# A change to a kernel

A Trainium2 kernel in raw Bass. Each change is traced through the code before it is run; then its result is given, and at the end why.

## The inputs

From the reference program:

~~~python
D_MODEL = 1024
BATCH = 1
SEQ = 512
DEPTH = 4
DEC_BATCH = 1
DEC_SEQ = 32
PAST_LEN = 256
CHUNK = 64
EPS = 1e-6
NEG_INF = -1e30
MIXER_PATTERN = ('gla', 'band_attn', 'rglru')
GLA_HEADS = 4
GLA_DK = D_MODEL // 2 // GLA_HEADS
GLA_DV = D_MODEL // GLA_HEADS
GLA_GATE_RANK = 16
GLA_GATE_TAU = 16.0
GLA_IN = 2 * GLA_HEADS * GLA_DK + 2 * GLA_HEADS * GLA_DV
ATT_HEADS = 16
ATT_DH = D_MODEL // ATT_HEADS
ATT_PREV_CHUNKS = 8
ATT_BAND = ATT_PREV_CHUNKS * CHUNK
ATT_MAX_REL = 128
LRU_WIDTH = ((4 * D_MODEL // 3 + 255) // 256) * 256
LRU_BLOCKS = 16
LRU_BLOCK = LRU_WIDTH // LRU_BLOCKS
CONV_WIDTH = 4
LRU_C = 8.0
D_FF = ((8 * D_MODEL // 3 + 255) // 256) * 256
kernel_name = 'hybrid_streaming_encoder_step'
~~~

The reference program's inputs, by name, type and shape:

~~~text
x_prompt: float32 [1, 512, 1024]
x_sample: float32 [1, 32, 1024]
state_l0_gla: float32 [1, 4, 128, 256]
cache_l1_k: float32 [1, 256, 16, 64]
cache_l1_v: float32 [1, 256, 16, 64]
state_l2_h: float32 [1, 1536]
state_l2_conv: float32 [1, 3, 1536]
state_l3_gla: float32 [1, 4, 128, 256]
l0_norm_mix: float32 [1024]
l0_gla_w_in: float32 [1024, 3072]
l0_gla_w_gate_a: float32 [1024, 16]
l0_gla_w_gate_b: float32 [16, 512]
l0_gla_b_gate: float32 [512]
l0_gla_head_norm: float32 [256]
l0_gla_w_out: float32 [1024, 1024]
l0_norm_ffn: float32 [1024]
l0_ffn_w_in: float32 [1024, 5632]
l0_ffn_w_out: float32 [2816, 1024]
l1_norm_mix: float32 [1024]
l1_att_w_qkv: float32 [1024, 3072]
l1_att_rel_bias: float32 [16, 257]
l1_att_w_out: float32 [1024, 1024]
l1_norm_ffn: float32 [1024]
l1_ffn_w_in: float32 [1024, 5632]
l1_ffn_w_out: float32 [2816, 1024]
l2_norm_mix: float32 [1024]
l2_lru_w_in: float32 [1024, 3072]
l2_lru_conv_w: float32 [4, 1536]
l2_lru_conv_b: float32 [1536]
l2_lru_w_rgate: float32 [16, 96, 96]
l2_lru_b_rgate: float32 [1536]
l2_lru_w_igate: float32 [16, 96, 96]
l2_lru_b_igate: float32 [1536]
l2_lru_lambda: float32 [1536]
l2_lru_w_out: float32 [1536, 1024]
l2_norm_ffn: float32 [1024]
l2_ffn_w_in: float32 [1024, 5632]
l2_ffn_w_out: float32 [2816, 1024]
l3_norm_mix: float32 [1024]
l3_gla_w_in: float32 [1024, 3072]
l3_gla_w_gate_a: float32 [1024, 16]
l3_gla_w_gate_b: float32 [16, 512]
l3_gla_b_gate: float32 [512]
l3_gla_head_norm: float32 [256]
l3_gla_w_out: float32 [1024, 1024]
l3_norm_ffn: float32 [1024]
l3_ffn_w_in: float32 [1024, 5632]
l3_ffn_w_out: float32 [2816, 1024]
final_norm: float32 [1024]
~~~

## The kernel

This version passes the check below. Parts that the changes do not touch are left out, as marked.

~~~python
from contextlib import ExitStack
import concourse.bass as bass
from concourse import mybir
F32 = mybir.dt.float32
F32R = mybir.dt.float32r
U32 = mybir.dt.uint32
ALU = mybir.AluOpType
ACT = mybir.ActivationFunctionType
AX = mybir.AxisListType
ds = bass.ds
P = 128
D_MODEL, SEQ, DEC_SEQ, PAST = 1024, 512, 32, 256
TOK = SEQ + DEC_SEQ
HALF = TOK // 2
XT = D_MODEL // P
# ... lines 16 to 37 left out
LRU_W, LRU_BLK, CONV_W, LRU_C = 1536, 96, 4, 8.0
# ... lines 39 to 69 left out
FT = D_FF // P
FH = FT // 2
KMAX = 12
KQ = XT // 2
UP_PAIRS = ("CCSSSSSSSSS", "SSSSSSSSSSS")
# ... lines 75 to 80 stand in the diff
         ("l0_gla_head_norm", VT), ("l3_gla_head_norm", VT)]
VEC_B = [("l2_lru_conv_b", LT), ("l2_lru_b_rgate", LT), ("l2_lru_b_igate", LT), ("l2_lru_lambda", LT),
# ... lines 83 to 85 left out
    at, out = 0, {}
# ... lines 87 to 97 left out
    at, base = 0, {}
# ... lines 99 to 106 left out
def up_plan(layers):
    number, buffer, h_count, n = {}, {}, {}, 0
    for i in range(layers):
        for hf in range(2):
            run = 0
            for u, kind in enumerate(up_kinds(i, hf, layers)):
                h_count[i, hf, u] = max(h_count.values(), default=0) + (kind == "S")
                run = run + 1 if kind == "S" else 0
# ... lines 115 to 120 stand in the diff
    s_no, s_buf, h_no = up_plan(layers)
    b_no = {at: n for n, at in enumerate(at for at in s_no if s_buf[at] == "B")}
# ... lines 123 to 130 left out
    last = layers - 1
    ctx = ExitStack()
    with ctx:
        def sb(name, shape, dt=F32, c=ctx):
            return c.enter_context(nc.sbuf_tensor(name, shape, dt))
# ... lines 136 to 142 stand in the diff
        w_his, w_los = sb("w_hi", [P, 2 * KMAX + KQ, P], F32R), sb("w_lo", [P, 2 * KMAX + KQ, P], F32R)
        w_hi, w_lo = ([t[:, s * (KMAX + KQ):s * (KMAX + KQ) + KMAX, :] for s in range(2)] for t in (w_his, w_los))
        ident = sb("ident", [P, P])
# ... lines 146 to 156 left out
        rstd = sb("rstd", [P, TOK])
# ... lines 158 to 173 left out
        def make_ffn(a):
            with ExitStack() as c:
                sb("ffn_front0", [P, FH - 4, TOK], F32, c)
# ... lines 177 to 185 stand in the diff
        def make_gla(a):
            b = {n: a("gla_" + n, [P, TOK]) for n in
# ... lines 188 to 200 left out
                b["on"] = sb("gla_on", [P, XT, TOK], F32, c)
# ... lines 202 to 230 left out
        ST, FF, GL, AT, LR, EN = (with_region(m) for m in
                                  (make_start, make_ffn, make_gla, make_att, make_lru, make_end))
        slot = [ctx.enter_context(nc.psum_tensor(f"slot{s}", [P, 2, 512], F32)) for s in range(2)]
        aux = [ctx.enter_context(nc.psum_tensor(f"aux{i}", [P, 2, 512], F32)) for i in range(2)]
        A0, A1, A2, A3 = (aux[i // 2][:, i % 2, :] for i in range(4))
        def halves(ap):
            return ap.rearrange("p (a n) -> p a n", a=2)
        def one(t, m, cols=slice(0, TOK), rows=slice(0, P)):
            return t[rows, ds(m, 1), cols].rearrange("p a n -> p (a n)")
# ... lines 240 to 246 left out
        s_raw = [sem(f"raw_in{s}") for s in range(2)]
        s_mid, s_bm = sem("gla_mid"), sem("gla_b_from_mid")
        s_hi, s_lo, s_mm, s_free = sem("w_hi"), sem("w_lo"), sem("block_done"), sem("block_read")
        s_xt, s_x0, s_xhi, s_xlo = sem("x_turned"), sem("x_start"), sem("xg_hi"), sem("xg_lo")
        s_xsq, s_xad, s_sq = sem("x_square"), sem("square_added"), sem("squares_summed")
        s_st1, s_rms, s_inv, s_st2, s_rstd = (sem(n) for n in ("mean_mm", "rms", "inv_rms", "inv_spread", "inv_ready"))
# ... lines 253 to 260 stand in the diff
        s_asm = sem("gla_sample_scores")
        s_gbh, s_gbl = (sem("gla_" + n) for n in ("gate_b_then_low_hi", "gate_b_then_low_lo"))
        s_at0, s_sin, s_sout, s_hst, s_hrt, s_hn, s_on, s_yv, s_yhi, s_ylo = (sem("gla_" + n) for n in (
# ... lines 264 to 275 left out
        s_lyv, s_lyhi, s_lylo, s_tlm, s_tlr, s_tlo, s_le, s_l = (sem("lru_" + n) for n in (
            "y", "y_hi", "y_lo", "tail_turned", "tail_rows", "tail_out", "lam_exp", "lam"))
        s_xf, s_ym, s_ye, s_yd, s_ya, s_yo = (sem(n) for n in (
# ... lines 279 to 285 stand in the diff
        END_BANKS = ((A3, A2), (A0, A1))
        END_PARTS = ((slice(2 * P, TOK), (2, 3, QT)), (slice(0, 2 * P), (0, 1)))
# ... lines 288 to 318 left out
        def norm_after(i, what):
            if what == "mix_out":
                return f"l{i}_norm_ffn"
            return f"l{i + 1}_norm_mix" if i < last else "final_norm"
        def norm_no(i, name):
            if name == "mix_out":
                return stat_of[i, "ffn"]
            return stat_of[i + 1, "mix"] if i < last else stat_of["final"]
        def next_k(i, name):
            if name == "down0" and up_kinds(i, 1, layers)[0] == "S":
                return "seven"
            n = ORDER.index(name) + 1
            if n < len(ORDER):
                return {"mix_out": MIX_OUT_K[MIXERS[i]], "up0": XT, "down0": FH, "up1": XT, "down1": FH}[ORDER[n]]
            if i == last:
                return None
            return "low" if MIXERS[i + 1] == "gla" else XT
        def split_tiles(i, name):
# ... lines 337 to 346 stand in the diff
            return t[:, at:at + KQ, :].rearrange("p k n -> p (k n)")
        def tiles8(t, at):
            return t[:, at:at + 2 * KQ, :].rearrange("p (a k) n -> p a (k n)", k=KQ)
        def tiles_apart(t, at):
            return t[:, at:at + 3 * KQ, :].rearrange("p (a k) n -> p a (k n)", k=KQ)[:, 0:3:2, :]
        def one4(t, q):
            return t[:, :, ds(q, 1), :].rearrange("p a k n -> p a (k n)")
        def w_raw(at):
            if s_buf[at] == "B":
                return FF["raw_b"], 0, KQ
            return (raws, 0, KMAX) if pair_at(*at) % 2 == 0 else (raws, KMAX, 0)
# ... lines 358 to 360 left out
        def raw_apart(at):
            r, _, rest = w_raw(at)
            return tiles_apart(r, rest)
# ... lines 364 to 372 left out
        def low_part(par, n, tiles=None):
# ... lines 374 to 380 left out
        def _(sp):
# ... lines 382 to 409 left out
            def load(b, par, src, kt, free=None):
                if not (isinstance(b, int) and b < 2):
                    sp.wait_ge(*(free or (s_lo, b - 1)))
                sp.dma_start(raw[par][:, 0:kt, :], src).then_inc(s_raw[par], 16)
# ... lines 414 to 428 left out
            for i in range(layers):
# ... lines 430 to 532 left out
                for hf in range(2):
# ... lines 534 to 549 left out
                    def down_load(m2, free=None):
                        for j in range(2):
                            load(b0 + m2 * 2 + j, (b0 + j) % 2,
# ... lines 553 to 560 stand in the diff
            sp.wait_ge(s_ya, 1)
            sp.dma_start(y_rows[:, 3:4, :], EN["rows"][:, 3:4, :]).then_inc(s_yo, 16)
# ... lines 563 to 568 left out
        def _(act):
# ... lines 570 to 582 left out
            def xg_split(m, norm):
                act.activation(one(xg_hi, m), one(x, m), ACT.Copy, scale=gain(norm, m)).then_inc(s_xhi, 1)
# ... lines 585 to 647 left out
            def decay_abs():
# ... lines 649 to 652 left out
                act.activation(lam_t[0][:, :], lam_t[0][:, :], ACT.Exp, scale=-1.0).then_inc(s_le, 1)
            def gla(i, b0):
                gl = gla_no[i]
                def gate(h):
# ... lines 657 to 666 stand in the diff
                    act.wait_ge(s_bm, q + 1)
                    act.wait_ge(s_qe, q)
# ... lines 669 to 980 left out
            def project_out(i, name, b0, kt):
# ... lines 982 to 1005 left out
                else:
                    with act.Fori(1, XT // 2 - 1) as m2:
                        two(m2, kt)
                two(XT // 2 - 1, next_k(i, name))
# ... lines 1010 to 1016 stand in the diff
                if s_buf[at] == "B":
                    act.wait_ge(s_rawb, 48 * (b_no[at] + 1))
# ... lines 1019 to 1021 left out
            def hi_sums(at, b, prev):
                act.wait_ge(s_ws, 3 * s_no[at] + 1)
                act.wait_ge(s_mm, b - 1)
                act.activation(tiles8(w_his, w_slots(b % 2)[0]), tiles8(FF["s"], 0), ACT.Copy).then_inc(s_wh, 1)
            def hi_a11(at, b, prev):
                raw_landed(at, b)
                if prev == "S":
                    act.wait_ge(s_pr, 4 * s_no[at] - 2)
                else:
                    act.wait_ge(s_mm, b)
                act.activation(tiles4(w_his, w_slots(b % 2)[4]), raw4(at, 1), ACT.Copy).then_inc(s_wh, 1)
            def hi_more_sums(at, b, prev):
                act.wait_ge(s_ws, 3 * s_no[at] + 3)
                if prev == "S":
                    act.wait_ge(s_pr, 4 * s_no[at] - 1)
                else:
                    act.wait_ge(s_mm, b - 1)
# ... lines 1039 to 1056 stand in the diff
                else:
                    act.wait_ge(s_free, pair_at(i, hf, u) + 1)
                act.activation(FF["g"], FF["g"], ACT.Silu).then_inc(s_sg, 1)
            def h_high(i, hf, u, kinds):
                if kinds[u] == "S":
                    act.wait_ge(s_h, h_no[i, hf, u])
                else:
                    act.wait_ge(s_free, pair_at(i, hf, u) + 2)
                act.activation(one(FF["h_hi"], u), FF["u"], ACT.Copy).then_inc(s_hhi, 1)
# ... lines 1066 to 1079 stand in the diff
                    silu(i, hf, u, kinds)
                h_high(i, hf, u, kinds)
# ... lines 1082 to 1120 left out
            for i in range(layers):
# ... lines 1122 to 1124 left out
                for hf in range(2):
                    b0, q0, kinds = base[i, f"up{hf}"], (2 * i + hf) * FH, up_kinds(i, hf, layers)
                    for u in range(FH):
                        up_window(i, hf, u, kinds)
# ... lines 1129 to 1136 stand in the diff
                act.wait_ge(s_ea, c + 1)
                act.wait_ge(s_xad, XT - 3 + (XT - 2) * n)
                act.activation(sq_x[1][:, cols], one(x, XT - 1, cols), ACT.Square).then_inc(s_esq, 1)
                act.wait_ge(s_ym, XT - 2)
                act.activation(EN["xf"][1][:, cols], one(x, XT - 1, cols), ACT.Copy,
                               scale=gain("final_norm", XT - 1)).then_inc(s_exf, 1)
# ... lines 1143 to 1153 left out
        def _(dve):
# ... lines 1155 to 1172 left out
            def last_square(k):
                dve.wait_ge(s_xsq, XT * k)
                dve.wait_ge(s_xad, (XT - 2) * k)
                dve.tensor_tensor(sq_sum[:, :], sq_sum[:, :], sq_x[(XT - 1) % 2][:, :], ALU.add).then_inc(s_sq, 1)
            def xg_split(m, norm, u):
                dve.wait_ge(s_xhi, u + 1)
                dve.scalar_tensor_tensor(one(xg_lo, m), one(x, m), gain(norm, m), one(xg_hi, m).bitcast(F32),
                                         ALU.mult, ALU.subtract).then_inc(s_xlo, 1)
# ... lines 1181 to 1363 left out
                    dve.scalar_tensor_tensor(GL["on"][:, 2 * h + j, :], GL["o"][:, j, :], vec_a[:, hn + j:hn + j + 1],
                                             GL["inv"][:, :], ALU.mult, ALU.mult).then_inc(s_on, 1)
# ... lines 1366 to 1419 left out
                dve.tensor_tensor(GL["low"][mid, :], GL["low_in"][mid, :], GL["low"][mid, :].bitcast(F32),
                                  ALU.subtract).then_inc(s_gbl, 1)
# ... lines 1422 to 1644 left out
                def add(n):
                    m = LRU_OUT[n][0]
                    dve.wait_ge(s_mm, out + n + 1)
                    dve.tensor_tensor(halves(one(x, m)), slot[(out + n) % 2][:, :, 0:HALF], halves(one(x, m)),
                                      ALU.add).then_inc(s_free, 1)
# ... lines 1650 to 1696 left out
            def project_out(i, name, b0, kt):
# ... lines 1698 to 1726 left out
                two(XT // 2 - 1, next_k(i, name))
            raw_off = [0, 0]
# ... lines 1729 to 1735 stand in the diff
                if s_buf[at] == "B":
                    dve.wait_ge(s_rawb, 48 * (b_no[at] + 1))
# ... lines 1738 to 1740 left out
            def w_sums(at, b):
                (r, first, rest), s, n, to = w_raw(at), FF["s"], 3 * s_no[at], sum_at(b % 2)
                raw_landed(at, b)
                dve.tensor_tensor(tiles8(s, to[0]), tiles8(r, rest), tiles4(r, first).unsqueeze(1).broadcast_to([P, 2, KQ * P]),
                                  ALU.add).then_inc(s_ws, 1)
                dve.wait_ge(s_ws, n + 1)
                dve.tensor_tensor(tiles4(s, to[2]), tiles4(s, to[0]), raw4(at, 1), ALU.add).then_inc(s_ws, 1)
                dve.wait_ge(s_ws, n + 2)
                dve.tensor_tensor(tiles4(s, to[3]), tiles4(s, to[2]), raw4(at, 2), ALU.add).then_inc(s_ws, 1)
            def lo_sums(at, b):
                to = w_slots(b % 2)[0]
                dve.wait_ge(s_wh, 3 * s_no[at] + 1)
                dve.tensor_tensor(tiles8(w_los, to), tiles8(FF["s"], 0), tiles8(w_his, to).bitcast(F32),
                                  ALU.subtract).then_inc(s_wl, 1)
            def lo_a11(at, b, n):
                to = w_slots(b % 2)[4]
                dve.wait_ge(s_wh, 3 * s_no[at] + n)
                dve.tensor_tensor(tiles4(w_los, to), raw4(at, 1), tiles4(w_his, to).bitcast(F32),
                                  ALU.subtract).then_inc(s_wl, 1)
            def lo_more_sums(at, b, n):
                to = min(w_slots(b % 2)[2:4])
                dve.wait_ge(s_wh, 3 * s_no[at] + n)
# ... lines 1763 to 1780 stand in the diff
                dve.wait_ge(s_hlo, (2 * at[0] + at[1]) * FH + at[2])
                if at[2] == 0:
                    dve.wait_ge(s_xd, XT * (2 * at[0] + 1))
                cd = up_banks(at[1], at[2], p0)[0]
# ... lines 1785 to 1795 left out
            def product(i, hf, u, kinds):
# ... lines 1797 to 1801 left out
                else:
                    dve.wait_ge(s_mm, b + 2)
                    dve.tensor_tensor(FF["y"][:, 2:4, :], up_banks(hf, u, p0)[1][:, :, 0:HALF], FF["y"][:, 0:2, :],
                                      ALU.mult).then_inc(s_free, 1)
            def h_low(i, hf, u):
# ... lines 1807 to 1818 stand in the diff
                dve.scalar_tensor_tensor(tq[:, 2, :], xq[:, 3, :], -1.0, tq[:, 0, :], ALU.mult, ALU.subtract).then_inc(s_tdve, 1)
# ... lines 1820 to 1826 stand in the diff
                at, b, p0 = (i, hf, u), pair_at(i, hf, u), pair_at(i, hf, u) % 2
                if kinds[u] == "S":
# ... lines 1829 to 1893 left out
            for i in range(layers):
# ... lines 1895 to 1897 left out
                for hf in range(2):
                    b0, q0, kinds = base[i, f"up{hf}"], (2 * i + hf) * FH, up_kinds(i, hf, layers)
                    for u in range(FH):
                        up_window(i, hf, u, kinds)
# ... lines 1902 to 1909 stand in the diff
                rows = slice(at, at + in_.shape[0])
# ... lines 1911 to 2372 left out
            def seven_products(i, hf, u, b):
# ... lines 2374 to 2376 left out
                def times(to, w_at, hi, lo, start, stop, low_ready):
# ... lines 2378 to 2382 left out
                    for k in range(KQ):
                        ins = pe.matmul(to, w_los[:, w_at + k, :], hi(k), start=False, stop=(stop and k == KQ - 1),
                                        skip_group_check=True)
# ... lines 2386 to 2388 left out
                def from_x(k0, half):
                    cols = slice(half * HALF, (half + 1) * HALF)
# ... lines 2391 to 2397 stand in the diff
                times(d_, at[1], *from_t(1), True, True, (s_wl, 3 * n + 1)).then_inc(s_pr, 1)
                pe.wait_ge(s_wh, third)
                times(b_, at[2], *from_t(2), True, True, (s_wl, third)).then_inc(s_mm, 1)
                pe.wait_ge(s_wh, 3 * n + 3)
                times(a, at[4], *from_x(0, 0), True, True, (s_wl, 3 * n + 3)).then_inc(s_pr, 1)
                pe.wait_ge(s_out7, 5 * n + 1)
                times(c, at[3], *from_x(KQ, 1), False, True, (s_wl, 3 * n + 3)).then_inc(s_pr, 1)
                pe.wait_ge(s_hi, b + 2)
# ... lines 2406 to 2411 stand in the diff
                    mm_block(b0, p0, kt, hi, lo, ready=ready, free=free)
                    whole_block(b0 + 1, 1 - p0, kt, hi, lo, free=free)
                with pe.Fori(1, XT // 2) as m2:
                    whole_block(b0 + m2 * 2, p0, kt, hi, lo)
                    whole_block(b0 + m2 * 2 + 1, 1 - p0, kt, hi, lo)
            for i in range(layers):
# ... lines 2418 to 2422 left out
                for hf in range(2):
                    b0 = base[i, f"up{hf}"]
                    kinds = up_kinds(i, hf, layers)
                    for u, kind in enumerate(kinds):
# ... lines 2427 to 2433 left out
                        else:
                            for j, bank in enumerate(up_banks(hf, u, b0 % 2)):
                                whole_block(b + j, (b0 + j) % 2, XT, xg_hi, xg_lo, bank=bank,
                                            free=b + j - 1 if hf == 0 and u == 1 else b - 2)
# ... lines 2438 to 2443 stand in the diff
        def _(pool):
# ... lines 2445 to 2464 left out
                def add(m, par):
                    pool.wait_ge(s_xsq, m + (XT * (k - 1) + 1))
                    if m > 1:
                        pool.wait_ge(s_xad, m + ((XT - 2) * (k - 1) - 1))
                    pool.tensor_tensor(sq_sum[:, :], sq_sum[:, :], sq_x[par][:, :], ALU.add).then_inc(s_xad, 1)
# ... lines 2470 to 2511 left out
            def lru(i, b0):
# ... lines 2513 to 2545 left out
                for n in range(XT * LRU_BLOCKS + LRU_PERIOD):
# ... lines 2547 to 2555 stand in the diff
         (1, LRU_W), (1, CPAD, LRU_W), (1, LRU_W), (1, CPAD, LRU_W), (1, 4, 128, 256), (1, 4, 128, 256)]
# ... lines 2557 to 2574 left out
~~~

## The check

Each version is built for the chip and then run in the instruction-level simulator with its race detector on. The run must end, and the outputs must be finite and agree with the reference within bounds. A version can fail by a data race, a semaphore race, a deadlock, NaN or inf, wrong values, a read of memory that it has not written, or a refusal by the build. The simulator fills memory that was never written with NaN and refuses most reads of bytes that still belong to an earlier tile.

## Change 1, to the kernel above

~~~diff
--- before.py
+++ after.py
@@ -75,6 +75,9 @@
 LAST_PAIRS = "SSSSSSSSSSS"
 T_X_AT, T_HI_AT = (1, 2, 5, 6), (3, 4, 7, 8)
 T_SUM_AT, T_LO_AT = (0, 3, 8, 11), (7, 8, 15, 16)
+H_SUM_AT, T_DVE, T_ACT = (0, 3, 7, 11), 32, 12
+DOWN_PAIRS = (3, 5)
+KX = FH - XT
 VEC_A = [("l0_norm_mix", XT), ("l0_norm_ffn", XT), ("l1_norm_mix", XT), ("l1_norm_ffn", XT),
          ("l2_norm_mix", XT), ("l2_norm_ffn", XT), ("l3_norm_mix", XT), ("l3_norm_ffn", XT),
          ("final_norm", XT), ("l0_gla_b_gate", 4), ("l3_gla_b_gate", 4),
@@ -115,6 +118,9 @@
                 if run:
                     number[i, hf, u], buffer[i, hf, u] = n, "BA"[(run - 1) % 2]
                     n += 1
+        for j in range(len(DOWN_PAIRS) if i < layers - 1 else 0):
+            number[i, "down", j], buffer[i, "down", j] = n, "BA"[j % 2]
+            n += 1
     return number, buffer, h_count
 def encoder_step(nc, d, o, layers=4):
     base, total_blocks = schedule(layers)
@@ -136,7 +142,13 @@
         def sem(name):
             return ctx.enter_context(nc.semaphore(name))
         x = sb("x", [P, XT, TOK])
+        with ExitStack() as front:
+            sb("xg_hi_front", [P, (XT - 2) * TOK + 2 * KX * P], F32, front)
+            down_v = sb("down_v", [P, HALF], F32, front)
         xg_hi = sb("xg_hi", [P, XT, TOK], F32R)
+        with ExitStack() as front:
+            sb("xg_lo_front", [P, (XT - 2) * TOK + 2 * KX * P], F32, front)
+            down_u2 = sb("down_u2", [P, HALF], F32, front)
         xg_lo = sb("xg_lo", [P, XT, TOK], F32R)
         raws = sb("raw", [P, 2 * KMAX, P])
         raw = [raws[:, s * KMAX:(s + 1) * KMAX, :] for s in range(2)]
@@ -177,9 +189,11 @@
                 xq = [sb(f"ffn_xq{n}", [P, 4, HALF], F32, c) for n in range(2)]
                 sb("ffn_front1", [P, FH - 4, TOK], F32, c)
                 tq = [sb(f"ffn_tq{n}", [P, 4, HALF], F32, c) for n in range(2)]
+                sb("ffn_front2", [P, 4 * HALF], F32, c)
+                hq, hs = (sb(n, [P, 4, KQ, HALF], F32, c) for n in ("ffn_h_whole", "ffn_h_sums"))
             b = dict(h_hi=a("h_hi", [P, FH, TOK], F32R), h_lo=a("h_lo", [P, FH, TOK], F32R), y=a("ffn_y", [P, 4, HALF]),
                      t_hi=a("ffn_t_hi", [P, 4, KQ, HALF], F32R), t_lo=a("ffn_t_lo", [P, 4, KQ, HALF], F32R),
-                     raw_b=a("ffn_raw_b", [P, 2 * XT, P]), s=a("ffn_w_sums", [P, 4 * KQ, P]), xq=xq, tq=tq)
+                     raw_b=a("ffn_raw_b", [P, 2 * XT, P]), s=a("ffn_w_sums", [P, 4 * KQ, P]), xq=xq, tq=tq, hq=hq, hs=hs)
             b["g"] = b["y"][:, 0:2, :].rearrange("p a n -> p (a n)")
             b["u"] = b["y"][:, 2:4, :].rearrange("p a n -> p (a n)")
             return b
@@ -253,8 +267,8 @@
         s_sg, s_h, s_hhi, s_hlo = sem("ffn_silu"), sem("ffn_h"), sem("h_hi"), sem("h_lo")
         s_rawb, s_ws, s_wh, s_wl, s_pr = (sem("seven_" + n) for n in ("raw_b_in", "w_sums", "w_hi", "w_lo", "product"))
         s_out7, s_dcp, s_tact, s_tdve, s_xd = sem("seven_summed"), sem("seven_d_b_copied"), sem("t_act"), sem("t_dve"), sem("x_from_scaled")
-        s_wb, s_gm, s_z, s_abs, s_exp, s_ln, s_mn, s_g, s_b, s_e, s_df, s_ekd = (sem("gla_" + n) for n in (
-            "gate_b_in", "gate_mm", "z", "abs", "exp", "ln", "min", "g", "cumsum", "exps", "diff", "exp_kd"))
+        s_wb, s_gm, s_z, s_ez, s_ln, s_mn, s_g, s_b, s_e, s_df, s_ekd = (sem("gla_" + n) for n in (
+            "gate_b_in", "gate_mm", "z", "abs_then_exp", "ln", "min", "g", "cumsum", "exps", "diff", "exp_kd"))
         s_qe, s_ke, s_kd, s_vtm, s_vte, s_kdm, s_kde, s_atm, s_ate, s_um, s_s, s_om, s_oe, s_sil = (sem("gla_" + n) for n in (
             "qe", "ke", "kd", "v_turned", "v_rows", "kd_turned", "kd_rows", "scores", "masked", "outer", "state",
             "o_mm", "o_read", "silu"))
@@ -279,7 +293,7 @@
             "end_x_gain", "end_turned", "end_rows", "end_scaled_dve", "end_scaled_act", "y_out"))
         s_eh, s_ea, s_esq, s_exf, s_esum, s_est, s_erms, s_einv, s_etn = (sem("end_part_" + n) for n in (
             "mm", "x", "square", "x_gain", "squares_summed", "mean_mm", "rms", "inv_rms", "turned"))
-        s_hp = sem("head_square")
+        s_hp, s_hx = sem("head_square"), sem("down_h_whole")
         def one3(t, n, a, b, parts=slice(0, P)):
             return t[parts, ds(n, 1), a:b].rearrange("p a n -> p (a n)")
         ORDER = ["mix_in", "mix_out", "up0", "down0", "up1", "down1"]
@@ -337,10 +351,16 @@
             return XT * (1 + 2 * i + (name == "down1"))
         v_sum, u2_sum = sq_x[0][:, 0:HALF], sq_x[1][:, 0:HALF]
         def up_banks(hf, u, p0):
-            pair = aux if u % 2 == 0 and (hf or u) else slot
+            pair = aux if hf != "down" and u % 2 == 0 and (hf or u) else slot
             return pair[p0], pair[1 - p0]
         def pair_at(i, hf, u):
+            if hf == "down":
+                return base[i, "down1"] + DOWN_PAIRS[u]
             return base[i, f"up{hf}"] + 2 * u
+        def extra_raw(p0):
+            return raw[p0][:, KQ:KQ + 2 * KX, :].rearrange("p (k a) n -> p k a n", a=2)
+        def extra(t):
+            return t[:, XT - 2:XT, :].rearrange("p a n -> p (a n)")[:, 0:2 * KX * P].rearrange("p (a k n) -> p a k n", a=2, k=KX)
         def w_slots(p0):
             return ((0, 4, 8, 12, 20, 16, 24), (20, 24, 16, 12, 4, 0, 8))[p0]
         def tiles4(t, at):
@@ -553,8 +573,33 @@
                                  wo[:, hf * FH:(hf + 1) * FH, ds(m2 * (2 * P) + j * P, P)], FH, free=None if j else free)
                     after = after_seven(i, hf, FH)
                     down_load(0, after and after[0])
-                    with sp.Fori(1, XT // 2) as m2:
-                        down_load(m2)
+                    if hf == 0 or i == last:
+                        with sp.Fori(1, XT // 2) as m2:
+                            down_load(m2)
+                        continue
+                    def wo_tiles(k0, k1, m, n=1):
+                        return wo[:, FH + k0:FH + k1, m * P:(m + n) * P]
+                    def pair_load(j):
+                        at = (i, "down", j)
+                        b, p1, m = pair_at(*at), pair_at(*at) % 2, DOWN_PAIRS[j]
+                        (into, first, rest) = w_raw(at)
+                        here, there = (s_rawb, s_rawb) if s_buf[at] == "B" else (s_raw[p1], s_raw[1 - p1])
+                        sp.dma_start(into[:, first:first + KQ, :], wo_tiles(0, KQ, m + 1)).then_inc(here, 16)
+                        sp.dma_start(into[:, rest:rest + KQ, :], wo_tiles(KQ, XT, m + 1)).then_inc(there, 16)
+                        sp.dma_start(into[:, rest + KQ:rest + 3 * KQ, :], wo_tiles(0, XT, m)).then_inc(there, 16)
+                    def extra_load(j):
+                        p1, m = pair_at(i, "down", j) % 2, DOWN_PAIRS[j]
+                        sp.dma_start(extra_raw(p1).rearrange("p k a n -> p k (a n)"), wo_tiles(XT, FH, m, 2)).then_inc(s_raw[p1], 16)
+                    sp.wait_ge(s_lo, b0)
+                    pair_load(0)
+                    load(b0 + 2, b0 % 2, wo_tiles(0, FH, 2), FH)
+                    sp.wait_ge(s_lo, b0 + 2)
+                    extra_load(0)
+                    sp.wait_ge(s_lo, b0 + 4)
+                    pair_load(1)
+                    sp.wait_ge(s_ws, 3 * s_no[i, "down", 1] + 1)
+                    extra_load(1)
+                    load(b0 + 7, (b0 + 7) % 2, wo_tiles(0, FH, XT - 1), FH, free=(s_lo, b0 + 7))
             y_rows = o[0].rearrange("a (t p) n -> (a p) t n", p=P)
             sp.wait_ge(s_yd, 1)
             sp.dma_start(y_rows[:, 2:3, :], EN["rows"][:, 2:3, :]).then_inc(s_yo, 16)
@@ -657,10 +702,10 @@
                     q = h + 4 * gl
                     act.wait_ge(s_z, q + 1)
                     act.wait_ge(s_g, q)
-                    act.activation(GL["ez"][:, :], GL["z"][:, :], ACT.Abs).then_inc(s_abs, 1)
-                    act.wait_ge(s_abs, q + 1)
-                    act.activation(GL["ez"][:, :], GL["ez"][:, :], ACT.Exp, scale=-1.0).then_inc(s_exp, 1)
-                    act.wait_ge(s_exp, q + 1)
+                    act.activation(GL["ez"][:, :], GL["z"][:, :], ACT.Abs).then_inc(s_ez, 1)
+                    act.wait_ge(s_ez, 2 * q + 1)
+                    act.activation(GL["ez"][:, :], GL["ez"][:, :], ACT.Exp, scale=-1.0).then_inc(s_ez, 1)
+                    act.wait_ge(s_ez, 2 * q + 2)
                     act.activation(GL["ez"][:, :], GL["ez"][:, :], ACT.Ln, bias=1.0).then_inc(s_ln, 1)
                 def decays(h):
                     q, dec = h + 4 * gl, GL["dec"][h % 2]
@@ -1010,7 +1055,7 @@
             def raw_used(at, b):
                 if s_buf[at] == "B":
                     for par in range(2):
-                        raw_off[par] -= 16
+                        raw_off[par] -= 0 if at[1] == "down" and par == b % 2 else 16
                 else:
                     raw_off[1 - b % 2] += 16
             def raw_landed(at, b):
@@ -1039,18 +1084,69 @@
                 act.activation(tiles8(w_his, min(w_slots(b % 2)[2:4])), tiles8(FF["s"], 2 * KQ), ACT.Copy).then_inc(s_wh, 1)
             def hi_rest(at, b):
                 act.wait_ge(s_mm, b)
-                act.activation(tiles_apart(w_his, w_slots(b % 2)[5]), raw_apart(at), ACT.Copy).then_inc(s_hi, 2)
+                act.activation(tiles_apart(w_his, w_slots(b % 2)[5]), raw_apart(at), ACT.Copy).then_inc(s_hi, 1 if at[1] == "down" else 2)
                 raw_used(at, b)
+            def hi_extra(at, b):
+                p1, second = b % 2, at[2] > 0
+                if second:
+                    raw_off[p1] += 16
+                act.wait_ge(s_raw[p1], (b - p1) * 8 + (16 + raw_off[p1]))
+                if second:
+                    act.wait_ge(s_mm, b)
+                act.activation(extra(xg_hi)[:, 0, :, :], extra_raw(p1)[:, :, 0, :], ACT.Copy)
+                act.activation(extra(xg_hi)[:, 1, :, :], extra_raw(p1)[:, :, 1, :], ACT.Copy, scale=-1.0).then_inc(s_hi, 1)
+            def t_half(i, q):
+                act.wait_ge(s_tdve, T_DVE * i + 16 + H_SUM_AT[q] + 3)
+                act.activation(one4(FF["t_hi"], q), one4(FF["hs"], q), ACT.Copy).then_inc(s_tact, 1)
+            def project_seven(i, b0):
+                p0 = b0 % 2
+                b3 = b0 + DOWN_PAIRS[0]
+                one_at, two_at = (i, "down", 0), (i, "down", 1)
+                def x_ready(m):
+                    act.wait_ge(s_xd, XT * (2 * i + 1) + m + 1)
+                    x_square(norm_no(i, "down1"), m, m % 2, first=(m == 0))
+                    xg_split(m, norm_after(i, "down1"))
+                split(b0 + 1, 1 - p0, FH)
+                t_half(i, 0)
+                t_half(i, 1)
+                split(b0 + 2, p0, FH)
+                x_ready(0)
+                t_half(i, 2)
+                t_half(i, 3)
+                hi_sums(one_at, b3, None)
+                hi_more_sums(one_at, b3, None)
+                hi_extra(one_at, b3)
+                x_ready(1)
+                hi_a11(one_at, b3, None)
+                hi_rest(one_at, b3)
+                x_ready(2)
+                copy_product(one_at, b3 % 2, "d")
+                copy_product(one_at, b3 % 2, "b")
+                hi_sums(two_at, b3 + 2, "S")
+                hi_a11(two_at, b3 + 2, "S")
+                hi_more_sums(two_at, b3 + 2, "S")
+                hi_rest(two_at, b3 + 2)
+                hi_extra(two_at, b3 + 2)
+                copy_product(two_at, b3 % 2, "d")
+                copy_product(two_at, b3 % 2, "b")
+                x_ready(3)
+                x_ready(4)
+                split(b0 + 7, 1 - p0, FH)
+                split(b0 + 8, p0, next_k(i, "down1"))
+                x_ready(5)
+                x_ready(6)
+                x_ready(7)
             def copy_product(at, p0, which):
                 n = s_no[at]
+                v_to, u2_to = (down_v[:, :], down_u2[:, :]) if at[1] == "down" else (v_sum, u2_sum)
                 if which == "d":
                     act.wait_ge(s_pr, 4 * n + 1)
                     if n:
                         act.wait_ge(s_out7, 5 * n)
-                    act.activation(v_sum, up_banks(at[1], at[2], p0)[0][:, 1, 0:HALF], ACT.Copy).then_inc(s_dcp, 1)
+                    act.activation(v_to, up_banks(at[1], at[2], p0)[0][:, 1, 0:HALF], ACT.Copy).then_inc(s_dcp, 1)
                 else:
                     act.wait_ge(s_mm, pair_at(*at) + 1)
-                    act.activation(u2_sum, up_banks(at[1], at[2], p0)[1][:, 1, 0:HALF], ACT.Copy).then_inc(s_dcp, 1)
+                    act.activation(u2_to, up_banks(at[1], at[2], p0)[1][:, 1, 0:HALF], ACT.Copy).then_inc(s_dcp, 1)
             def silu(i, hf, u, kinds):
                 if kinds[u] == "S":
                     act.wait_ge(s_out7, 5 * s_no[i, hf, u] + 4)
@@ -1066,14 +1162,14 @@
             def t_x(i, q):
                 norm, xq = f"l{i}_norm_ffn", FF["xq"][q % 2]
                 if q >= 2:
-                    act.wait_ge(s_tdve, 16 * i + T_SUM_AT[q - 2] + 3)
+                    act.wait_ge(s_tdve, T_DVE * i + T_SUM_AT[q - 2] + 3)
                 elif i:
-                    act.wait_ge(s_tdve, 16 * i)
+                    act.wait_ge(s_tdve, T_DVE * i)
                 act.activation(xq[:, 0:2, :].rearrange("p a n -> p (a n)"), one(x, q), ACT.Copy, scale=gain(norm, q))
                 act.activation(xq[:, 2:4, :].rearrange("p a n -> p (a n)"), one(x, q + KQ), ACT.Copy,
                                scale=gain(norm, q + KQ)).then_inc(s_tact, 1)
             def t_high(i, q):
-                act.wait_ge(s_tdve, 16 * i + T_SUM_AT[q] + 3)
+                act.wait_ge(s_tdve, T_DVE * i + T_SUM_AT[q] + 3)
                 act.activation(one4(FF["t_hi"], q), FF["tq"][q % 2][:, :, :], ACT.Copy).then_inc(s_tact, 1)
             def finish(i, hf, u, kinds):
                 if kinds[u] == "S":
@@ -1129,8 +1225,10 @@
                     finish(i, hf, FH - 1, kinds)
                     if i == last and hf == 1:
                         last_project(i, base[i, "down1"], FH)
+                    elif hf:
+                        project_seven(i, base[i, "down1"])
                     else:
-                        project_out(i, f"down{hf}", base[i, f"down{hf}"], FH)
+                        project_out(i, "down0", base[i, "down0"], FH)
             n, y_rows = stat_of["final"] - 1, o[0].rearrange("a (t p) n -> (a p) t n", p=P)
             for c, (cols, tiles) in enumerate(END_PARTS):
                 t = tiles[1]
@@ -1729,7 +1827,7 @@
             def raw_used(at, b):
                 if s_buf[at] == "B":
                     for par in range(2):
-                        raw_off[par] -= 16
+                        raw_off[par] -= 0 if at[1] == "down" and par == b % 2 else 16
                 else:
                     raw_off[1 - b % 2] += 16
             def raw_landed(at, b):
@@ -1763,18 +1861,126 @@
                 dve.tensor_tensor(tiles8(w_los, to), tiles8(FF["s"], 2 * KQ), tiles8(w_his, to).bitcast(F32),
                                   ALU.subtract).then_inc(s_wl, 1)
             def lo_rest(at, b):
-                to = w_slots(b % 2)[5]
-                dve.wait_ge(s_hi, b + 2)
+                to, inc = w_slots(b % 2)[5], 1 if at[1] == "down" else 2
+                dve.wait_ge(s_hi, b + 1 if at[1:] == ("down", 1) else b + 2)
                 dve.tensor_tensor(tiles_apart(w_los, to), raw_apart(at), tiles_apart(w_his, to).bitcast(F32),
-                                  ALU.subtract).then_inc(s_lo, 2)
+                                  ALU.subtract).then_inc(s_lo, inc)
                 raw_used(at, b)
+            def lo_extra(at, b):
+                p1 = b % 2
+                if at[2]:
+                    raw_off[p1] += 16
+                dve.wait_ge(s_hi, b + 2 if at[2] else b + 1)
+                dve.tensor_tensor(extra(xg_lo)[:, 0, :, :], extra_raw(p1)[:, :, 0, :], extra(xg_hi)[:, 0, :, :].bitcast(F32),
+                                  ALU.subtract)
+                dve.scalar_tensor_tensor(extra(xg_lo)[:, 1, :, :], extra_raw(p1)[:, :, 1, :], -1.0,
+                                         extra(xg_hi)[:, 1, :, :].bitcast(F32), ALU.mult, ALU.subtract).then_inc(s_lo, 1)
             def c_plus_d(at, p0):
                 dve.wait_ge(s_dcp, 2 * s_no[at] + 1)
-                dve.tensor_tensor(v_sum, up_banks(at[1], at[2], p0)[0][:, 0, 0:HALF], v_sum, ALU.add).then_inc(s_out7, 1)
+                v = down_v[:, :] if at[1] == "down" else v_sum
+                dve.tensor_tensor(v, up_banks(at[1], at[2], p0)[0][:, 0, 0:HALF], v, ALU.add).then_inc(s_out7, 1)
             def a_plus_b(at, p0):
                 dve.wait_ge(s_pr, 4 * s_no[at] + 2)
                 dve.wait_ge(s_dcp, 2 * s_no[at] + 2)
-                dve.tensor_tensor(u2_sum, up_banks(at[1], at[2], p0)[1][:, 0, 0:HALF], u2_sum, ALU.add).then_inc(s_out7, 1)
+                u2 = down_u2[:, :] if at[1] == "down" else u2_sum
+                dve.tensor_tensor(u2, up_banks(at[1], at[2], p0)[1][:, 0, 0:HALF], u2, ALU.add).then_inc(s_out7, 1)
+            def down_middle(at, b):
+                n, cd = s_no[at], up_banks(at[1], at[2], b % 2)[0]
+                dve.wait_ge(s_pr, 4 * n + 4)
+                dve.wait_ge(s_out7, 5 * n + 2)
+                dve.wait_ge(s_xd, XT * (2 * at[0] + 1) + DOWN_PAIRS[at[2]])
+                dve.tensor_tensor(FF["y"][:, 1:3, :], cd[:, :, 0:HALF], down_u2[:, :].unsqueeze(1).broadcast_to([P, 2, HALF]),
+                                  ALU.add).then_inc(s_free, 1)
+                dve.tensor_tensor(down_v[:, :], down_v[:, :], down_u2[:, :], ALU.add).then_inc(s_out7, 1)
+                dve.wait_ge(s_free, b + 1)
+                dve.tensor_tensor(FF["y"][:, 1, :], FF["y"][:, 1, :], rstd[:, HALF:TOK], ALU.mult)
+            def down_ends(at, b):
+                n, ab = s_no[at], up_banks(at[1], at[2], b % 2)[1]
+                dve.wait_ge(s_mm, b + 2)
+                dve.wait_ge(s_out7, 5 * n + 3)
+                dve.tensor_tensor(FF["y"][:, 3, :], ab[:, 1, 0:HALF], down_v[:, :], ALU.add).then_inc(s_out7, 1)
+                dve.tensor_tensor(FF["y"][:, 0, :], ab[:, 0, 0:HALF], rstd[:, 0:HALF], ALU.mult).then_inc(s_free, 1)
+                dve.wait_ge(s_out7, 5 * n + 4)
+                dve.tensor_tensor(FF["y"][:, 2:4, :], FF["y"][:, 2:4, :], halves(rstd[:, :]), ALU.mult).then_inc(s_out7, 1)
+            def down_adds(at, b):
+                m = DOWN_PAIRS[at[2]]
+                dve.wait_ge(s_free, b + 2)
+                dve.tensor_tensor(one(x, m), FF["g"], one(x, m), ALU.add).then_inc(s_xd, 1)
+                dve.wait_ge(s_out7, 5 * s_no[at] + 5)
+                dve.tensor_tensor(one(x, m + 1), one(x, m + 1), FF["u"], ALU.subtract).then_inc(s_xd, 1)
+            def h_sum(i, q):
+                at, hq, tq = T_DVE * i + 16 + H_SUM_AT[q], FF["hq"][:, :, q, :], FF["hs"][:, :, q, :]
+                dve.wait_ge(s_hx, XT * i + 2 * q + 2)
+                dve.tensor_tensor(tq[:, 0:2, :], hq[:, 0:4:3, :], hq[:, 1:2, :].broadcast_to([P, 2, HALF]),
+                                  ALU.subtract).then_inc(s_tdve, 1)
+                dve.wait_ge(s_tdve, at + 1)
+                dve.scalar_tensor_tensor(tq[:, 2, :], hq[:, 3, :], -1.0, tq[:, 0, :], ALU.mult, ALU.subtract).then_inc(s_tdve, 1)
+                dve.wait_ge(s_tdve, at + 2)
+                dve.scalar_tensor_tensor(tq[:, 3, :], tq[:, 2, :], -1.0, hq[:, 2, :], ALU.mult, ALU.subtract).then_inc(s_tdve, 1)
+            def h_sum_low(i, q):
+                dve.wait_ge(s_tact, T_ACT * i + 8 + q + 1)
+                dve.tensor_tensor(one4(FF["t_lo"], q), one4(FF["hs"], q), one4(FF["t_hi"], q).bitcast(F32),
+                                  ALU.subtract).then_inc(s_tdve, 1)
+            def project_seven(i, b0):
+                p0, norm = b0 % 2, norm_after(i, "down1")
+                b3 = b0 + DOWN_PAIRS[0]
+                one_at, two_at = (i, "down", 0), (i, "down", 1)
+                def add(m, b):
+                    dve.wait_ge(s_mm, b + 1)
+                    if m:
+                        dve.wait_ge(s_xd, XT * (2 * i + 1) + m)
+                    dve.tensor_tensor(FF["y"][:, 0:2, :], slot[b % 2][:, :, 0:HALF], halves(rstd[:, :]), ALU.mult).then_inc(s_free, 1)
+                    dve.wait_ge(s_free, b + 1)
+                    dve.tensor_tensor(one(x, m), FF["g"], one(x, m), ALU.add).then_inc(s_xd, 1)
+                def low(m):
+                    xg_split(m, norm, m + split_tiles(i, "down1"))
+                split(b0 + 1, 1 - p0, FH)
+                h_sum(i, 0)
+                h_sum(i, 1)
+                h_sum_low(i, 0)
+                add(0, b0)
+                split(b0 + 2, p0, FH)
+                h_sum(i, 2)
+                low(0)
+                h_sum_low(i, 1)
+                h_sum(i, 3)
+                h_sum_low(i, 2)
+                w_sums(one_at, b3)
+                h_sum_low(i, 3)
+                add(1, b0 + 1)
+                lo_sums(one_at, b3)
+                lo_more_sums(one_at, b3, 2)
+                lo_extra(one_at, b3)
+                low(1)
+                add(2, b0 + 2)
+                lo_a11(one_at, b3, 3)
+                lo_rest(one_at, b3)
+                low(2)
+                c_plus_d(one_at, b3 % 2)
+                a_plus_b(one_at, b3 % 2)
+                w_sums(two_at, b3 + 2)
+                lo_sums(two_at, b3 + 2)
+                lo_a11(two_at, b3 + 2, 2)
+                lo_more_sums(two_at, b3 + 2, 3)
+                down_middle(one_at, b3)
+                down_ends(one_at, b3)
+                lo_rest(two_at, b3 + 2)
+                lo_extra(two_at, b3 + 2)
+                down_adds(one_at, b3)
+                c_plus_d(two_at, b3 % 2)
+                low(3)
+                low(4)
+                a_plus_b(two_at, b3 % 2)
+                split(b0 + 7, 1 - p0, FH)
+                down_middle(two_at, b3 + 2)
+                down_ends(two_at, b3 + 2)
+                down_adds(two_at, b3 + 2)
+                split(b0 + 8, p0, next_k(i, "down1"))
+                low(5)
+                low(6)
+                add(7, b0 + 7)
+                last_square(norm_no(i, "down1"))
+                low(7)
             def c_d_added(at, p0):
                 dve.wait_ge(s_pr, 4 * s_no[at] + 4)
                 dve.wait_ge(s_out7, 5 * s_no[at] + 2)
@@ -1807,12 +2013,12 @@
                 dve.wait_ge(s_hhi, (2 * i + hf) * FH + u + 1)
                 dve.tensor_tensor(one(FF["h_lo"], u), FF["u"], one(FF["h_hi"], u).bitcast(F32), ALU.subtract).then_inc(s_hlo, 1)
             def t_sum(i, q):
-                at, xq, tq = 16 * i + T_SUM_AT[q], FF["xq"][q % 2], FF["tq"][q % 2]
-                dve.wait_ge(s_tact, 8 * i + T_X_AT[q])
+                at, xq, tq = T_DVE * i + T_SUM_AT[q], FF["xq"][q % 2], FF["tq"][q % 2]
+                dve.wait_ge(s_tact, T_ACT * i + T_X_AT[q])
                 if q >= 2:
-                    dve.wait_ge(s_tdve, 16 * i + T_LO_AT[q - 2])
+                    dve.wait_ge(s_tdve, T_DVE * i + T_LO_AT[q - 2])
                 elif i:
-                    dve.wait_ge(s_tdve, 16 * i)
+                    dve.wait_ge(s_tdve, T_DVE * i)
                 dve.tensor_tensor(tq[:, 0:2, :], xq[:, 0:4:3, :], xq[:, 1:2, :].broadcast_to([P, 2, HALF]),
                                   ALU.subtract).then_inc(s_tdve, 1)
                 dve.wait_ge(s_tdve, at + 1)
@@ -1820,7 +2026,7 @@
                 dve.wait_ge(s_tdve, at + 2)
                 dve.scalar_tensor_tensor(tq[:, 3, :], tq[:, 2, :], -1.0, xq[:, 2, :], ALU.mult, ALU.subtract).then_inc(s_tdve, 1)
             def t_low(i, q):
-                dve.wait_ge(s_tact, 8 * i + T_HI_AT[q])
+                dve.wait_ge(s_tact, T_ACT * i + T_HI_AT[q])
                 dve.tensor_tensor(one4(FF["t_lo"], q), FF["tq"][q % 2][:, :, :], one4(FF["t_hi"], q).bitcast(F32),
                                   ALU.subtract).then_inc(s_tdve, 1)
             def finish(i, hf, u, kinds):
@@ -1902,8 +2108,10 @@
                     finish(i, hf, FH - 1, kinds)
                     if i == last and hf == 1:
                         last_project(i, base[i, "down1"], FH)
+                    elif hf:
+                        project_seven(i, base[i, "down1"])
                     else:
-                        project_out(i, f"down{hf}", base[i, f"down{hf}"], FH)
+                        project_out(i, "down0", base[i, "down0"], FH)
         @block.tensor
         def _(pe):
             def turn(out, in_, at=0):
@@ -2391,7 +2599,7 @@
                     return (lambda k: xg_hi[:, k0 + k, cols]), (lambda k: xg_lo[:, k0 + k, cols])
                 a11_second = u > 0 and up_kinds(i, hf, layers)[u - 1] == "S"
                 pe.wait_ge(s_free, b - 2)
-                pe.wait_ge(s_tdve, 16 * (i + 1))
+                pe.wait_ge(s_tdve, T_DVE * i + 16)
                 third = 3 * n + (3 if a11_second else 2)
                 pe.wait_ge(s_wh, 3 * n + 1)
                 times(c, at[0], *from_t(0), True, True, (s_wl, 3 * n + 1))
@@ -2406,6 +2614,63 @@
                 times(d_, at[5], *from_t(3), False, True, (s_lo, b + 2)).then_inc(s_pr, 1)
                 pe.wait_ge(s_out7, 5 * n + 2)
                 times(a, at[6], *from_x(KQ, 0), False, True, (s_lo, b + 2)).then_inc(s_mm, 1)
+            def seven_of_down(i, j):
+                at, h_hi, h_lo = (i, "down", j), FF["h_hi"], FF["h_lo"]
+                n, b = s_no[at], pair_at(*at)
+                (cd, ab), slots = up_banks("down", j, b % 2), w_slots(b % 2)
+                c, d_, a, b_ = cd[:, 0, 0:HALF], cd[:, 1, 0:HALF], ab[:, 0, 0:HALF], ab[:, 1, 0:HALF]
+                def times(to, w_at, hi, lo, start, low_ready):
+                    for k in range(KQ):
+                        pe.matmul(to, w_his[:, w_at + k, :], hi(k), start=(start and k == 0), stop=False, skip_group_check=True)
+                    for k in range(KQ):
+                        pe.matmul(to, w_his[:, w_at + k, :], lo(k), start=False, stop=False, skip_group_check=True)
+                    pe.wait_ge(*low_ready)
+                    for k in range(KQ):
+                        ins = pe.matmul(to, w_los[:, w_at + k, :], hi(k), start=False, stop=(start and k == KQ - 1),
+                                        skip_group_check=True)
+                    return ins
+                def of_t(s):
+                    return (lambda k: FF["t_hi"][:, s, k, :]), (lambda k: FF["t_lo"][:, s, k, :])
+                def of_h(k0, half):
+                    cols = slice(half * HALF, (half + 1) * HALF)
+                    return (lambda k: h_hi[:, k0 + k, cols]), (lambda k: h_lo[:, k0 + k, cols])
+                def rest_of(to, which, half, start):
+                    hi, lo = of_h(XT, half)
+                    for t, of, first in ((xg_hi, hi, True), (xg_hi, lo, False), (xg_lo, hi, False)):
+                        for k in range(KX):
+                            ins = pe.matmul(to, extra(t)[:, which, k, :], of(k), start=(start and first and k == 0),
+                                            stop=(t is xg_lo and k == KX - 1), skip_group_check=True)
+                    return ins
+                third = 3 * n + (3 if j else 2)
+                pe.wait_ge(s_free, b - 1)
+                pe.wait_ge(s_tdve, T_DVE * i + 32)
+                pe.wait_ge(s_wh, 3 * n + 1)
+                times(c, slots[0], *of_t(0), True, (s_wl, 3 * n + 1))
+                times(d_, slots[1], *of_t(1), True, (s_wl, 3 * n + 1)).then_inc(s_pr, 1)
+                pe.wait_ge(s_wh, third)
+                pe.wait_ge(s_free, b)
+                times(b_, slots[2], *of_t(2), True, (s_wl, third)).then_inc(s_mm, 1)
+                pe.wait_ge(s_wh, 3 * n + 3)
+                times(a, slots[4], *of_h(0, 0), True, (s_wl, 3 * n + 3)).then_inc(s_pr, 1)
+                pe.wait_ge(s_out7, 5 * n + 1)
+                times(c, slots[3], *of_h(KQ, 1), False, (s_wl, 3 * n + 3)).then_inc(s_pr, 1)
+                pe.wait_ge(s_hi, b + 2)
+                pe.wait_ge(s_lo, b + 2)
+                rest_of(c, 0, 1, False)
+                times(d_, slots[5], *of_t(3), False, (s_lo, b + 2))
+                rest_of(d_, 1, 0, False).then_inc(s_pr, 1)
+                pe.wait_ge(s_out7, 5 * n + 2)
+                times(a, slots[6], *of_h(KQ, 0), False, (s_lo, b + 2))
+                rest_of(a, 0, 0, False)
+                rest_of(b_, 1, 1, True).then_inc(s_mm, 1)
+            def project_seven(i, b0, ready):
+                p0, hi, lo = b0 % 2, FF["h_hi"], FF["h_lo"]
+                mm_block(b0, p0, FH, hi, lo, ready=ready, free=b0 - 2)
+                whole_block(b0 + 1, 1 - p0, FH, hi, lo, free=b0 - 2)
+                whole_block(b0 + 2, p0, FH, hi, lo)
+                seven_of_down(i, 0)
+                seven_of_down(i, 1)
+                whole_block(b0 + 7, 1 - p0, FH, hi, lo)
             def project_out(b0, kt, hi, lo, ready, free=None):
                 p0 = b0 % 2
                 if ready:
@@ -2438,6 +2703,8 @@
                     q0 = (2 * i + hf) * FH
                     if i == last and hf == 1:
                         last_project(base[i, "down1"], q0)
+                    elif hf:
+                        project_seven(i, base[i, "down1"], (s_hlo, lambda n: q0 + n + 1))
                     else:
                         project_out(base[i, f"down{hf}"], FH, FF["h_hi"], FF["h_lo"], (s_hlo, lambda n: q0 + n + 1), base[i, f"down{hf}"] - 2)
         @block.gpsimd
@@ -2547,9 +2814,18 @@
                     for g, m in groups_at(n):
                         group_step(g, m)
                 return ((s_tlo, 64),)
+            def whole_h(i):
+                pool.wait_ge(s_pr, 4 * s_no[i, 1, FH - 1] + 4)
+                for q in range(KQ):
+                    for half, k in ((0, q), (2, q + KQ)):
+                        pool.wait_ge(s_hlo, (2 * i + 1) * FH + k + 1)
+                        pool.tensor_tensor(FF["hq"][:, half:half + 2, q, :], halves(one(FF["h_hi"], k)).bitcast(F32),
+                                           halves(one(FF["h_lo"], k)).bitcast(F32), ALU.add).then_inc(s_hx, 1)
             for i in range(layers):
                 stored = {"gla": gla, "att": attention, "lru": lru}[MIXERS[i]](i, base[i, "mix_in"])
                 x_norm_sum(norm_no(i, "mix_out"), stored)
+                if i < last:
+                    whole_h(i)
                 x_norm_sum(norm_no(i, "down1"))
 _OUTS = [(1, SEQ, D_MODEL), (1, DEC_SEQ, D_MODEL), (1, 4, 128, 256), (1, 4, 128, 256),
          (1, SEQ, ATT_HEADS, ATT_DH), (1, SEQ, ATT_HEADS, ATT_DH), (1, DEC_SEQ, ATT_HEADS, ATT_DH), (1, DEC_SEQ, ATT_HEADS, ATT_DH),
~~~

### Trace

1. The diff, hunk by hunk.
- Constants: H_SUM_AT, T_DVE=32, T_ACT=12, DOWN_PAIRS=(3,5), KX.
- `up_plan`: two more sevens per layer below the last, buffers B then A.
- `down_v` and `down_u2` overlay the xg_hi and xg_lo tails; `hq` and `hs` overlay the FFN region.
- Semaphores: s_abs and s_exp merge into s_ez; s_hx is new.
- Helpers: `up_banks`, `pair_at`, `extra_raw`, `extra`.
- SP: `pair_load`, `extra_load`. ACT: `hi_extra`, `t_half`, `project_seven`. DVE: the matching lows, sums and adds. PE: `seven_of_down`. Pool: `whole_h`.
- The s_tdve and s_tact bases are rescaled.

2. Sizes. D_FF=2816, so FT=22, FH=11, KX=3. The xg front is 6*544+768=4032 words; `down_v` covers 4032..4303 of 4352. `extra` covers 3264..4031. They are disjoint and inside tiles 6 and 7.

3. FFN overlay. h_hi is 0..5983, h_lo ..11967, y ..13055, t_hi ..17407, t_lo ..21759. The front is 3808+2176+3808+2176+1088=13056, so `hq` is exactly t_hi and `hs` exactly t_lo. The region does not grow.

4. Does Pool overwrite t_hi while PE still reads it? `pool.wait_ge(s_pr, 4 * s_no[i, 1, FH - 1] + 4)` is the increment on `times(d_, at[5], *from_t(3)...)`, the last t read of the pair. The Trainium skill's TensorE page states that matmuls complete in program order. The h tiles are covered by `s_hlo ... + k + 1`. `hs` writes wait on s_hx, hence on the same point. Closed.

5. s_tdve in the down part: h_sum0 0-3, h_sum1 3-6, low0 7, h_sum2 7-10, low1 11, h_sum3 11-14, low2 15, low3 16. H_SUM_AT=(0,3,7,11) agrees and the total is 16, so 32 per layer. ACT adds 4 to 8, giving 12. `t_half(q)` overwrites hq q only after all three reads of q; `h_sum_low` then writes hs q in place at equal addresses. The last layer needs only T_DVE*i+16.

6. Algebra. Loads give a=(0:4, m+1), b=(4:8, m+1), then A11, A12 of m. Sums: s0=a+b, s1=A11+a, s2=s0+A11, s3=s2+A12. With a and b taken as a negated lower row this is Winograd: P5=s0*t0, P7=s1*t1, P6=s2*t2, P3=s3*B22, and b*t3 enters with plus. u2=P1+P6, c+u2 is the upper right, d+u2 the lower left, v=P5+P7+u2 the lower right. The lower row is negative, so `one(x, m + 1) ... ALU.subtract` is right. The extras of the lower row use `scale=-1.0` and -1.0 in the low part, with the same sign. `rest_of` halves: c(0,1), d(1,0), a(0,0), b(1,1), all matching.

7. PSUM. Each slot is [P,2,512] fp32, so a, b, c and d have a bank each. `rest_of(b_, 1, 1, True)` clears only b's bits; P6 was already copied, and `s_out7, 5 * n + 2` follows the copy. c and d resume after 5n+1, a after 5n+2. DVE reads c and d at s_pr 4n+4 and a and b at s_mm b+2. No two engines share a bank at once.

8. Bank reuse. Pair b0+3: cd is the slot of b0+1, with wait free b0+2; ab is the slot of b0+2, with wait free b0+3 before b_. Pair b0+5 waits b0+4 (`down_middle`) and b0+5 (`down_ends`). The up pair u=10 uses aux, so b0-2 suffices for b0 and b0+1.

9. Raw counts. Let D be the count on parity p1 once extra 0 lands and C the count on p0 after b0+2. Pair one adds nothing to p0: offset -16 there and 0 on p1, as `0 if ... par == b % 2` writes. Pair two adds 16 to p1 and 32 to p0, and its extra adds 16 to p1. `hi_extra` waits D+32, then b0+7 waits (two steps, offset +16) D+48. Block b0+8 on p0 is C+48. All agree. The `raw_landed` branch for buffer A is left out.

10. Can a shared DMA semaphore be met by a mixture? Extra 1 is issued after `s_ws ... + 1`, itself after pair two's data landed. `pair_load(1)` waits s_lo b0+4, which is `lo_extra(one)`, so extra 0 is consumed. Extras use raw tiles 4..9, apart from first tiles 0..3. Load b0+7 waits s_lo b0+7, after both parts of pair two. raw_b is reused after s_lo b0, the end of up1's last pair.

11. Weight slots. Slots 0, 1, 2 fill exactly the pair's own parity region, so b0+7's split may follow b_. Its wait line is left out; b0+6 would be enough. For pair one, a11 and rest wait s_mm b. For pair two, the pr 4n-2 and 4n-1 waits match the four increments of `seven_of_down`. `third` is 3n+2, then 3n+3, matching the two orders of ACT and DVE.

12. s_hi and s_lo. One: extra gives b+1, rest b+2; `lo_extra` waits b+1 and `lo_rest` b+2. Two: rest first, and the waits swap to b+1 and b+2. Each pair adds 2 in total.

13. Does an xg overlay meet live data? Up's last read of tiles 6 and 7 ends at s_mm b0, and ACT has waited b0+2 before `hi_extra`. The second extra waits s_mm b0+5. `x_ready(6)` waits the seventh s_xd, after pair two's last product. `down_v` is rewritten only after out7 5n; tile 7 is written only after add(7).

14. DVE reads after its own writes. y[1]'s multiply has no increment, but the following y[0] multiply has one, and `down_adds` waits s_free b+2 behind it in DVE's in-order queue. y[3] is guarded by 5n+4, y[2:4] by 5n+5, u2 by 5n+2. y reuse is guarded by the s_xd waits +3 and +5. s_out7 gets five per pair.

15. Deadlock search. ACT `t_half(0)` needs `h_sum(0)`, which needs Pool and up's last products. ACT `copy_product(two,"b")` needs b_, whose free b0+5 comes from `down_ends(one)`, earlier on DVE. DVE `low(3)` needs ACT past that copy, which needs nothing after `c_plus_d(two)`. DVE `lo_rest(two)` needs s_mm b0+5, already waited in `down_ends`. `extra_load(1)` needs only `w_sums(two)`. x_ready(4) precedes split(b0+7) on ACT, and low(4) precedes it on DVE. No cycle.

16. GLA gate: q pairs of increments precede gate q, so 2q+1 and 2q+2 are right. One semaphore goes and one comes, so their number is unchanged. In the change, Pool operands are SBUF only, and the F32R operands of matmuls are written through F32R views.

17. Weighing. No fault was found. The riskiest access is Pool's write of `hq` over t_hi, closed by the s_pr wait. What remains is the hidden A branch of `raw_landed`, the hidden `split`, and `after_seven`. The forecast is a pass.

Verdict before the run: it passes the check (chance of passing: 82 in 100).

### Result

The version passed the check. It also gave the right result on a Trainium2 chip.

## Why change 1 passed

A near version failed with a data race:

~~~text
RaceCondition: Single-core race (core 0)
READ(raw) without proper synchronization with prior op WRITE(raw) that updates raw_in0 to 720, but this READ only waited on raw_in0 >= 704. The prior op is SDMA packets on HWDGE queue of SP (qSPDynamicHW) engines 0,1,2,3,4,5,6,7,8,9,10,11,12,13,14,15 (#153 on engine 0).
Prior Instruction I-304 :  SP DMACopy wait:S[seven_w_sums]>=64 out=[dt.float32@raw_set+512:[[3072, 128], [256, 3], [1, 256]]] in=[dt.float32@in_l0_ffn_w_out_dram_set+2491008:[[1024, 128], [131072, 3], [1, 256]]] queue=qSPDynamicHW mode=Copy oob_is_err=True cce_op=AluOpType.bypass single_packet=False ant_dge_precooked=True  update:S[raw_in0]+=16
[cut]
~~~

From that version to this one:

~~~diff
--- before.py
+++ after.py
@@ -1056,5 +1056,5 @@
                 if s_buf[at] == "B":
                     for par in range(2):
-                        raw_off[par] -= 16
+                        raw_off[par] -= 0 if at[1] == "down" and par == b % 2 else 16
                 else:
                     raw_off[1 - b % 2] += 16
@@ -1828,5 +1828,5 @@
                 if s_buf[at] == "B":
                     for par in range(2):
-                        raw_off[par] -= 16
+                        raw_off[par] -= 0 if at[1] == "down" and par == b % 2 else 16
                 else:
                     raw_off[1 - b % 2] += 16
~~~

The weakest place is the running count on the raw semaphore of the pair's own parity. Down pair one sits in buffer B, so its main loads skip that semaphore, but `extra_load(0)` still adds 16 to it. `raw_used` must therefore leave that parity alone: `raw_off[par] -= 0 if at[1] == "down" and par == b % 2 else 16`.

The message names the DMA that brings raw_in0 to 720. Its wait on seven_w_sums>=64 is 3*21+1, and its output starts at raw+512, tile 4, with three runs of 256: this is `extra_load(1)` of layer 0. The count was 688 after extra 0; `pair_load(1)` makes it 704, the extra 720. `hi_extra` must wait for 688+32=720. With 16 taken off for both parities it waits for 704, which `pair_load(1)` alone meets. The reader is likely ACT's `hi_extra` of pair two, as `lo_extra` waits on s_hi only; the message does not name it.

The rule comes from the message, and the Trainium skill's DMA page agrees: data has landed only when the full increment has arrived. The DVE copy of the line keeps its own later raw waits in step. The near version on a chip: not run.

The trace in hindsight. The forecast was right. Step 9 decided it: it found "0 on p1" for pair one and D+32 for the second extra. Recounted, with D=688, that is 720, the value in the message; b0+7 at D+48 and b0+8 at C+48 also hold. Step 10 adds that the extra is issued only after pair two's data landed, so loads cannot be mixed in the count. Step 9 left the A branch of `raw_landed` open and step 11 the wait in `split`; both are left-out lines, and the simulator pass with the right chip result shows no fault there in those runs. Step 17 named the `hq` write as riskiest, while the near run broke at the count of step 9.

To carry over. When a change adds a DMA to a semaphore whose waits are computed from a block number plus an offset, recount the offset per parity after each load, and check that the wait for the last load cannot be met by the load before it.
